# A change to a kernel

A Trainium2 kernel in raw Bass for eight cores. Each change is traced through the code before it is run; then its result is given, and at the end why.

## The inputs

From the reference program:

~~~python
D_MODEL = 1024
BATCH = 8
SEQ = 4096
DEPTH = 1
DEC_BATCH = 8
DEC_SEQ = 64
CHUNK = 64
HEAD_DIM = 64
SSM_WIDTH = D_MODEL // 2
SSM_HEADS = SSM_WIDTH // HEAD_DIM
SSM_GROUPS = 2
D_STATE = 128
CONV_W = 4
CONV_DIM = SSM_WIDTH + 2 * SSM_GROUPS * D_STATE
ATTN_WIDTH = D_MODEL - SSM_WIDTH
ATTN_HEADS = ATTN_WIDTH // HEAD_DIM
KV_HEADS = 2
Q_PER_KV = ATTN_HEADS // KV_HEADS
WINDOW = 128
WIN_CHUNKS = WINDOW // CHUNK
D_FF = 256 * math.ceil(8 * D_MODEL / (3 * 256))
IN_COLS = SSM_WIDTH + CONV_DIM + SSM_HEADS + ATTN_WIDTH + 2 * KV_HEADS * HEAD_DIM
V_COL_START = IN_COLS - KV_HEADS * HEAD_DIM
LN_EPS = 1e-5
RMS_EPS = 1e-5
DEEPNORM_ALPHA = (2.0 * DEPTH) ** 0.25
DEEPNORM_BETA = (8.0 * DEPTH) ** -0.25
def setup_inputs(seed: int = 0) -> dict:
    key = jax.random.key(seed)
    ks = jax.random.split(key, 24)
    f32 = jnp.float32
    def nrm(k, shape, scale):
        return scale * jax.random.normal(k, shape, f32)
    x_prompt = nrm(ks[0], (BATCH, SEQ, D_MODEL), 1.0)
    x_sample = nrm(ks[1], (DEC_BATCH, DEC_SEQ, D_MODEL), 1.0)
    state_conv = nrm(ks[2], (DEPTH, DEC_BATCH, CONV_W - 1, CONV_DIM), 1.0)
    state_ssm = nrm(ks[3], (DEPTH, DEC_BATCH, SSM_HEADS, HEAD_DIM, D_STATE), 0.1)
    cache_k = nrm(ks[4], (DEPTH, DEC_BATCH, WINDOW, KV_HEADS, HEAD_DIM), 1.0)
    cache_v = nrm(ks[5], (DEPTH, DEC_BATCH, WINDOW, KV_HEADS, HEAD_DIM), 1.0)
    w_in = nrm(ks[6], (DEPTH, D_MODEL, IN_COLS), D_MODEL ** -0.5)
    w_in = w_in * jnp.where(jnp.arange(IN_COLS) >= V_COL_START, DEEPNORM_BETA, 1.0).astype(f32)
    conv_w = nrm(ks[7], (DEPTH, CONV_W, CONV_DIM), CONV_W ** -0.5)
    conv_b = nrm(ks[8], (DEPTH, CONV_DIM), 0.01)
    dt0 = jnp.exp(jax.random.uniform(ks[9], (DEPTH, SSM_HEADS), f32, math.log(1e-3), math.log(1e-1)))
    dt_bias = dt0 + jnp.log(-jnp.expm1(-dt0))
    a_log = jnp.log(jax.random.uniform(ks[10], (DEPTH, SSM_HEADS), f32, 1.0, 16.0))
    d_skip = 1.0 + nrm(ks[11], (DEPTH, SSM_HEADS), 0.1)
    ssm_norm_w = 1.0 + nrm(ks[12], (DEPTH, SSM_WIDTH), 0.02)
    attn_sinks = nrm(ks[13], (DEPTH, ATTN_HEADS), 0.5)
    w_out = nrm(ks[14], (DEPTH, D_MODEL, D_MODEL), DEEPNORM_BETA * D_MODEL ** -0.5)
    ln1_g = 1.0 + nrm(ks[15], (DEPTH, D_MODEL), 0.02)
    ln1_b = nrm(ks[16], (DEPTH, D_MODEL), 0.02)
    w_gate = nrm(ks[17], (DEPTH, D_MODEL, D_FF), D_MODEL ** -0.5)
    w_up = nrm(ks[18], (DEPTH, D_MODEL, D_FF), D_MODEL ** -0.5)
    w_down = nrm(ks[19], (DEPTH, D_FF, D_MODEL), DEEPNORM_BETA * D_FF ** -0.5)
    ln2_g = 1.0 + nrm(ks[20], (DEPTH, D_MODEL), 0.02)
    ln2_b = nrm(ks[21], (DEPTH, D_MODEL), 0.02)
    return {'x_prompt': x_prompt, 'x_sample': x_sample, 'state_conv': state_conv, 'state_ssm': state_ssm,
            'cache_k': cache_k, 'cache_v': cache_v, 'w_in': w_in, 'conv_w': conv_w, 'conv_b': conv_b,
            'dt_bias': dt_bias, 'a_log': a_log, 'd_skip': d_skip, 'ssm_norm_w': ssm_norm_w,
            'attn_sinks': attn_sinks, 'w_out': w_out, 'ln1_g': ln1_g, 'ln1_b': ln1_b, 'w_gate': w_gate,
            'w_up': w_up, 'w_down': w_down, 'ln2_g': ln2_g, 'ln2_b': ln2_b}
~~~

## The kernel

This version passes the check below. Parts that the changes do not touch are left out, as marked.

~~~python
import numpy as np
import ml_dtypes
from contextlib import ExitStack
import concourse.bass as bass
import concourse.mybir as mybir
from concourse.bass_utils import run_bass_kernel_spmd
F32 = mybir.dt.float32
BF16 = mybir.dt.bfloat16
F32R = mybir.dt.float32r
AF = mybir.ActivationFunctionType
ALU = mybir.AluOpType
ALPHA = 2.0 ** 0.25
LN_EPS = 1e-5
RMS_EPS = 1e-5
IDF, TRI, MST, ONE, CW, CBI, DTB, ALOG, SNK, TOKM, MHALF = 0, 128, 256, 384, 512, 544, 552, 560, 568, 576, 577
G1C, B1C, DSK, WN, L1G, L1B, L2G, L2B, NCF = 584, 592, 600, 608, 1120, 2144, 3168, 4192, 5216
IDB, BIAS, NCB = 0, 128, 2176
NPC, RING = 43, 6
P_Z, P_Q, P_KV, P_X, P_G, P_D = 0, 2, 4, 5, 9, 31
def interleave(main, side, first=0):
    out, n, done = [], len(main) - first, 0
    for k, item in enumerate(main):
        out.append(item)
        if k >= first:
            due = len(side) * (k - first + 1) // n
            out += side[done:due]
            done = due
    return out + side[done:]
def build(NP=32):
    nc = bass.Bass("TRN2", target_bir_lowering=False)
    TALL = NP * 128
    NT = NP // 4 + 1
    LAST = NT - 1
    NB = [1] + [4] * (NP // 4)
    def g0(t):
        return 4 * t - 3 if t else 0
    def row0(t, b):
        return (4 * (t - 1) + b) * 128
    def din(name, shape, dt=F32):
        return nc.dram_tensor(name, shape, dt, kind="ExternalInput").ap()
    def dout(name, shape, dt=F32):
        return nc.dram_tensor(name, shape, dt, kind="ExternalOutput").ap()
# ... lines 43 to 47 left out
    cf_d = din("cf", [128, NCF])
# ... lines 49 to 63 left out
    wscr = nc.dram_tensor("wscr", [NPC, 128, 2048], BF16, kind="Internal").ap()
    wscr_v = [wscr[i].rearrange("p (k c) -> p k c", c=256) for i in range(NPC)]
    es = ExitStack()
    with es:
        def sb(name, shape, dt=F32):
            return es.enter_context(nc.sbuf_tensor("sb_" + name, shape, dt))
        def sem(name):
            return es.enter_context(nc.semaphore(name))
        cf = sb("cf", [128, NCF])
# ... lines 73 to 76 left out
        slots = [sb(f"slot{i}", [128, 8, 256], BF16) for i in range(RING)]
# ... lines 78 to 80 left out
        xb = hT[:].rearrange("p a b -> p (a b)").rearrange("p (b c) -> p b c", b=4)
# ... lines 82 to 88 left out
        def sample(*dims):
            n, o = int(np.prod(dims)), taken[0]
            taken[0] += n
            ap = free_b[:, o:o + n]
            return ap if len(dims) == 1 else ap.rearrange("p (a b) -> p a b", b=dims[1])
        decay_s = sample(2048).bitcast(F32).rearrange("p (h l) -> p h l", h=8)
        MT_s, xT_s, UPP_s, UQ_s = sample(8, 128), sample(8, 128), sample(8, 128), sample(4, 128)
# ... lines 96 to 99 left out
        UPP = sb("up", [128, 8, 512], BF16)
        UQ = sb("uq", [128, 4, 512], BF16)
        UZ = sb("uz", [128, 4, 512], BF16)
# ... lines 103 to 105 left out
        MT = [pre_ld[:, 1024 + 512 * i:1536 + 512 * i].bitcast(BF16).rearrange("p (h l) -> p h l", h=8)
              for i in range(2)]
        L_t = sb("L", [128, 8, 128])
        L = L_t[:]
# ... lines 110 to 117 left out
        halo = sb("halo", [128, 8, 3], BF16)
        halo_s = sb("halo_s", [128, 8, 3])
        S = sb("S", [128, 512])
        Sbf = sb("Sb", [128, 512], BF16)
        F1 = [sb(f"F1{i}", [128, 512]) for i in range(2)]
        acc = F1
# ... lines 124 to 128 left out
        PT = [xT[:, 2 * i:2 * i + 2, :] for i in range(2)]
# ... lines 130 to 142 left out
        def ln_small(k):
            return {n_: sb(f"{k}_{n_}", [128, w]) for n_, w in (("st", 12), ("mv", 2), ("ve", 1), ("rstd", 1), ("nmr", 1))}
        ln1 = [ln_small(f"l1{i}") for i in range(5)]
        ln2 = [ln_small(f"l2{i}") for i in range(5)]
        def ix(t, b):
            return b if t else 4
        def nd(t):
            return 5 if t == 1 else 4
        def rows(t, b):
            return hb[t % 2][b] if t else hbS
        def cols(b):
            return slice(b * 128, (b + 1) * 128)
        def x_of(t, kc, b):
            return xT[:, kc, cols(b)] if t else xT_s[:, kc, :]
        def up_of(t, c, b):
            return UPP[:, c, cols(b)] if t else UPP_s[:, c, :]
        def pre_of(t):
            return Upre if t else Upre_s
        def decay_of(t):
            return decay if t else decay_s
        def MT_of(t, par):
            return MT[par] if t else MT_s
        def e_of(t, k, b):
            n8 = nd(t if t else 1) * 8
            o = k * n8 + 8 * ix(t, b)
            return edt[:, o:o + 8]
        banks = [es.enter_context(nc.psum_tensor(f"bank{2 * i}", [128, 1024], F32)) for i in range(4)]
        def bank(k):
            return banks[k // 2][:, k % 2 * 512:(k % 2 + 1) * 512]
        def pair(k):
            return banks[k // 2][:]
        def cfc(off, n):
            return cf[:, off:off + n]
# ... lines 176 to 184 left out
            "pe_dn", "pe_ini", "pe_gus", "pe_hts"))
        act_ab, act_tap, act_silu, act_dt, act_edt, act_sb, act_sq, act_n1, act_n2, act_kvo = map(sem, (
            "act_ab", "act_tap", "act_silu", "act_dt", "act_edt", "act_sb", "act_sq", "act_n1", "act_n2", "act_kvo"))
        dve_init, dve_kvh, dve_hal, dve_halo, dve_cv, dve_dt, dve_dtA, dve_cum, dve_L, dve_xdt, dve_xdte, dve_MT = map(
            sem, ("dve_init", "dve_kvh", "dve_hal", "dve_halo", "dve_cv", "dve_dt", "dve_dtA", "dve_cum", "dve_L",
                  "dve_xdt", "dve_xdte", "dve_MT"))
        dve_S, dve_F1, dve_g, dve_gn, dve_den, dve_l1, dve_l2, dve_so, dve_hts, dve_zs = map(sem, (
            "dve_S", "dve_F1", "dve_g", "dve_gn", "dve_den", "dve_l1", "dve_l2", "dve_so", "dve_hts", "dve_zs"))
        pool_rms, pool_l1, pool_l2, pool_h, pool_y = map(sem, (
            "pool_rms", "pool_l1", "pool_l2", "pool_h", "pool_y"))
        d_cf, d_cb, d_halo, d_ini, d_out, d_tok, d_tail, d_so, d_wout, d_wdt = map(sem, (
            "d_cf", "d_cb", "d_halo", "d_ini", "d_out", "d_tok", "d_tail", "d_so", "d_wout", "d_wdt"))
        d_conv = [sem(f"d_conv{i}") for i in range(15)]
        d_first = [sem(f"d_first{i}") for i in range(P_G)]
        d_store = [sem(f"d_store{i}") for i in range(P_G)]
        d_xbs, d_xs, d_ys, d_rows = sem("d_xbs"), sem("d_xs"), sem("d_ys"), sem("d_rows")
# ... lines 201 to 204 left out
        def chunks(w):
            return 8 if w < P_D or (w - P_D) % 3 < 2 else 6
# ... lines 207 to 218 left out
                        if st == "st" and (tt, b) in ((0, 0), (LAST, 3)):
                            s_.append(("so", tt, 0))
                slots_.append(s_)
            return slots_
        def projections(t):
            out = [("kvh", t, 0)]
            tiles = [0, 1] if t == 1 else [t]
            for st, n in (("z", 2), ("q", 2), ("k", 1), ("v", 1), ("kvo", 1), ("hal", 1), ("x", 4)):
                for i in range(n):
                    out += [(st, u, i) for u in tiles if st != "kvo" or u in (0, LAST)]
                if st == "v":
                    out.append(("dt", t, 0))
            return out
        def norm2(t):
            return [(t, b) for b in range(4)] + ([(0, 0)] if t == 1 else [])
        ORDER = [("xb", 0, 0), ("xb", 1, 0), ("ini", 0, 0), ("xt", 0, 0)] + [("xt", 1, c) for c in range(4)]
        left = []
        for t in range(1, NT + 1):
            side = list(left)
            if t > 2:
                for n, (u, b) in enumerate(norm2(t - 2)):
                    side.insert(min(len(side), 2 * n + 1), ("la", u, b))
                side += [("lb", u, b) for u, b in norm2(t - 2)]
            if t > 1:
                side += [("ht", t - 1, c) for c in range(8)]
                if t == 2:
                    side += [("hts", 0, 0), ("ha", 0, 0)]
                side += [("ha", t - 1, 0)]
            proj = projections(t) if t < NT else []
            ORDER += interleave(proj, side, 1) if proj else side
            conv = []
            for u in ([0, 1] if t == 1 else [t] if t < NT else []):
                for c in range(9):
                    conv += [("cv", u, c)] if c < 8 else [("halo", u, 0)]
                    conv += [("cs", u, c - 1)] if c else []
            gu = [("gu", t - 1, i) for i in range(11)] if t > 1 else []
            ORDER += interleave(gu, conv) if gu else conv
            if t + 1 < NT:
                ORDER.append(("xb", t + 1, 0))
            dn = [("dn", t - 1, u) for u in range(4 * nd(t - 1))] if t > 1 else []
            xts = [("xt", t + 1, c) for c in range(4)] if t + 1 < NT else []
# ... lines 260 to 277 left out
            stage_count[item[0]] = stage_count.get(item[0], 0) + 1
            seq[item] = stage_count[item[0]]
        def no(st, t, i=0):
            return seq[(st, t, i)]
        LOADS, load_no, slot_sum = [], {}, []
        for it in range(1, NT + 1):
            for t, ws in ((it, range(P_G)), (it - 1, range(P_G, NPC))):
                if 1 <= t < NT:
                    for w in ws:
                        n = load_no[(t, w)] = len(LOADS)
                        LOADS.append((t, w))
                        slot_sum.append((slot_sum[n - RING] if n >= RING else 0) + 16 * (n >= P_G))
        def group(w):
            return ((w - P_G) // 2, 2) if w < P_D else (11 + (w - P_D) // 3, 3)
        def slot_of(t, w):
            return load_no[(max(t, 1), w)] % RING
        def piece_here(e, t, w):
            n = load_no[(max(t, 1), w)]
            if n < P_G:
                e.wait_ge(d_first[w], 16)
            else:
                e.wait_ge(d_slot[n % RING], slot_sum[n])
        def used(t, w):
            if w < 2:
                return pe_z, no("z", t, w)
            if w < 4:
                return pe_q, 2 * no("q", t, w - 2)
            if w == P_KV:
                if t in (1, LAST):
                    return pe_kvo, 1 if t == 1 else 2
                return pe_v, no("v", t)
            if w < P_G:
                return (pe_tail, 4 + w - P_X + 1) if t == LAST else (pe_x, 2 * no("x", t, w - P_X))
            if w < P_D:
                i, up = (w - P_G) // 2, (w - P_G) % 2
                return (pe_gus, 2 * i + 1 + up) if t == 1 else (pe_gu, 4 * no("gu", t, i) - 1 + up)
            return pe_dn, no("dn", t, (w - P_D) // 3 * nd(t) + nd(t) - 1)
        def kbs(gb):
            return [1] if gb == 1 else [0, 1]
        HN, n = {}, 0
        for st, t, i in ORDER:
# ... lines 319 to 324 left out
        EV, BK = {}, {}
        def ev_part(key, less):
            return EV[key][0], EV[key][1] - less
        def sp_program():
            e = nc.sync
            e.dma_start(out=cb[:], in_=cb_d[:, :]).then_inc(d_cb, 16)
            e.dma_start(out=cf[:, 0:L1G], in_=cf_d[:, 0:L1G]).then_inc(d_cf, 16)
            e.dma_start(out=halo_s[:].rearrange("p a b -> p (a b)"), in_=halo_d[:, :]).then_inc(d_halo, 16)
            e.dma_start(out=kvtok[:, 0:128], in_=ck_d[:, :]).then_inc(d_ini, 16)
            e.dma_start(out=kvtok[:, 128:256], in_=cv_d[:, :]).then_inc(d_ini, 16)
            e.dma_start(out=sbuf_s[:], in_=sinit_d[:, :]).then_inc(d_ini, 16)
            def load(n):
                t, w = LOADS[n]
                e.wait_ge(*used(*LOADS[n - RING]))
                if w < P_G:
                    e.wait_ge(d_store[w], 16)
                elif t == 1:
                    e.wait_ge(d_conv[group(w)[0]], 16 * group(w)[1])
                nk = chunks(w)
                e.dma_start(out=slots[n % RING][:, 0:nk, :], in_=wscr_v[w][:, 0:nk, :]).then_inc(d_slot[n % RING], 16)
            def store(w):
                piece_here(e, 1, w)
                e.dma_start(out=wscr_v[w], in_=slots[w % RING][:]).then_inc(d_store[w], 16)
            def load_x(t):
                for b in range(4):
                    if t >= 3:
                        e.wait_ge(d_y[t % 2][b], 16 * ((t - 1) // 2))
                    r0 = row0(t, b)
                    e.dma_start(out=hb[t % 2][b][:], in_=x_d[r0:r0 + 128, :]).then_inc(d_x[b], 16)
            for w in range(P_G):
                store(w)
            e.dma_start(out=hbS[0:64, :], in_=xs_d[:, :]).then_inc(d_xs, 16)
            load_x(1)
            e.dma_start(out=cf[:, L1G:], in_=cf_d[:, L1G:]).then_inc(d_rows, 16)
            for n in range(P_G, len(LOADS)):
                t, w = LOADS[n]
                if w == P_D and t + 1 < NT:
                    load_x(t + 1)
                load(n)
            e.wait_ge(d_out, 16 * 2)
            e.wait_ge(d_tok, 16 * 4)
            e.wait_ge(d_tail, 16 * 2)
            e.wait_ge(d_so, 16 * 2)
            e.wait_ge(d_ys, 16)
            for j in range(2):
                for b in range(4):
                    e.wait_ge(d_y[j][b], 16 * len(range(2 - j, NT, 2)))
        def pool_program():
            e = nc.gpsimd
            def convert(w):
                n = chunks(w) * 256
                e.dma_start(out=wscr[w][:, 0:n], in_=wp_d[w][:, 0:n]).then_inc(d_conv[group(w)[0]], 16)
            def rsqrt(var, s, mine, n):
                e.tensor_scalar(out=s["ve"][:], in0=var, scalar1=LN_EPS, scalar2=None, op0=ALU.add).then_inc(mine, 1)
                e.wait_ge(mine, n + 1)
                e.tensor_tensor(out=s["rstd"][:], in0=s["ve"][:], in1=mhalf, op=ALU.pow).then_inc(mine, 1)
                e.wait_ge(mine, n + 2)
                e.tensor_scalar(out=s["nmr"][:], in0=s["mv"][:, 0:1], scalar1=s["rstd"][:], scalar2=-1.0, op0=ALU.mult,
                                op1=ALU.mult).then_inc(mine, 1)
            def affine(dst, gcol, bcol, mine, n):
                e.tensor_tensor(out=dst[:], in0=dst[:], in1=cfc(gcol, 1024), op=ALU.mult).then_inc(mine, 1)
                e.wait_ge(mine, n + 1)
                e.tensor_tensor(out=dst[:], in0=dst[:], in1=cfc(bcol, 1024), op=ALU.add).then_inc(mine, 1)
            def load_cast(w):
                n = load_no[(1, w)]
                if n >= RING:
                    e.wait_ge(*used(1, LOADS[n - RING][1]))
                    e.wait_ge(d_store[LOADS[n - RING][1]], 16)
                e.dma_start(out=slots[n % RING][:].rearrange("p k c -> p (k c)"), in_=wp_d[w]).then_inc(d_first[w], 16)
            def load_rows(t):
                for b in range(4):
                    r0 = row0(t, b)
                    e.dma_start(out=xb[:, b, :], in_=x_d[r0:r0 + 128, :]).then_inc(d_xb[b], 16)
            l1n, l2n, hn, yn = [0], [0], [0], [0]
            for st, t, i in ORDER:
                gb = g0(t) + i
                if st == "xb":
                    if t == 0:
                        e.dma_start(out=xb_s[0:64, :], in_=xs_d[:, :]).then_inc(d_xbs, 16)
                        load_cast(0)
                    else:
                        if t > 2:
                            e.wait_ge(pe_gu, 4 * no("gu", t - 2, 10))
                        if t != 2:
                            load_rows(t)
                        if t == 1:
                            for w in range(1, RING):
                                load_cast(w)
                            e.dma_start(out=wdt[:].rearrange("p k c -> p (k c)"), in_=w_dt_d[:, :]).then_inc(d_wdt, 16)
                            for w in range(RING, P_G):
                                load_cast(w)
                            e.dma_start(out=wout[:].rearrange("p k c -> p (k c)"), in_=w_out_d[:, :]).then_inc(d_wout, 16)
                            e.wait_ge(pe_xt, no("xt", 1, 3))
                            load_rows(2)
                            for w in range(P_G, NPC):
                                convert(w)
                elif st == "kvo":
                    e.wait_ge(act_kvo, no("kvo", t))
                    if t == 0:
                        e.dma_start(out=ks_d[0:64, :], in_=ck_d[64:128, :]).then_inc(d_out, 16)
                        e.dma_start(out=vs_d[0:64, :], in_=cv_d[64:128, :]).then_inc(d_out, 16)
                        e.dma_start(out=ks_d[64:128, :], in_=kvtok[0:64, 0:128]).then_inc(d_tok, 16)
                        e.dma_start(out=vs_d[64:128, :], in_=kvtok[0:64, 128:256]).then_inc(d_tok, 16)
# ... lines 428 to 438 left out
                elif st == "oa":
                    e.wait_ge(dve_l1, 3 * no("oa", t, i))
                    rsqrt(ln1[ix(t, i)]["mv"][:, 1:2], ln1[ix(t, i)], pool_l1, l1n[0])
                    l1n[0] += 3
                elif st == "ha":
                    e.wait_ge(*((pe_ht, no("ht", t, 7)) if t else (pe_hts, 1)))
                    if t == 0:
                        e.wait_ge(d_rows, 16)
                    for b in range(NB[t]):
                        affine(rows(t, b), L1G, L1B, pool_h, hn[0])
                        hn[0] += 2
                elif st == "la":
                    e.wait_ge(dve_l2, 3 * no("la", t, i))
                    rsqrt(ln2[ix(t, i)]["mv"][:, 1:2], ln2[ix(t, i)], pool_l2, l2n[0])
                    l2n[0] += 3
# ... lines 454 to 463 left out
        def pe_program():
            e = nc.tensor
            def claim(ks, key, n=1):
                for k in ks:
                    if released[k]:
                        e.wait_ge(*released[k])
                emptied[ks[0]] += n
                for k in ks:
                    released[k] = (evac[ks[0]], emptied[ks[0]])
                EV[key], BK[key] = released[ks[0]], ks[0]
                return ks[0]
            rot = {"dense": 0, "pair": 0, "ht": 0, "dn": 0, "gu": 0}
            def dense(key, n=1):
                rot["dense"] += 1
                return bank(claim([rot["dense"] % 4], key, n))
            def two(key, n=1, tail_=False):
                rot["pair"] += 1
                k = 2 + 2 * (rot["pair"] % 3) if not tail_ else 4 + 2 * (rot["pair"] % 2)
                return claim([k, k + 1], key, n)
            e.wait_ge(d_cb, 16)
            for st, t, i in ORDER:
                nb, gb = (NB[t] if t < NT else 0), g0(t) + i
                T, par = nb * 128, gb % 2
                if st == "xt":
                    k = two(("xt", t, i))
                    pt = bank(k).bitcast(BF16)
                    if t == 0:
                        e.wait_ge(d_xbs, 16)
                        e.wait_ge(dve_init, 1)
                        for c in range(8):
                            m = e.transpose(pt[:, cols(c)], xb_s[:, cols(c)], ident_b)
# ... lines 495 to 498 left out
                            for b in range(4):
                                m = e.transpose(pt[:, cols(4 * c + b)], xb[:, b, cols(2 * i + c)], ident_b)
                    m.then_inc(pe_xt, 1)
                elif st == "ini":
                    e.wait_ge(d_ini, 48)
                    e.wait_ge(d_cf, 16)
                    pt = bank(two(("ini", 0), 2))
                    e.transpose(pt[:, 0:128], kvtok[:, 0:128], ident_f).then_inc(pe_ini, 1)
                    pt = bank(two(("ini", 1), 2))
                    for c in range(4):
                        m = e.transpose(pt[:, cols(c)], sbuf_s[:, cols(c)], ident_f)
                    m.then_inc(pe_ini, 1)
                elif st == "z":
                    if i == 0:
                        for c in range(nb):
                            e.wait_ge(*EV[("xt", t, c)])
                    piece_here(e, t, P_Z + i)
                    sl = slots[slot_of(t, P_Z + i)]
                    for b in range(0, nb, 2):
                        pt = dense(("z", t, i, b))
                        for bb in range(b, min(b + 2, nb)):
                            for kc in range(8):
                                m = e.matmul(pt[:, (bb - b) * 256:(bb - b + 1) * 256], x_of(t, kc, bb), sl[:, kc, :],
                                             start=kc == 0, stop=kc == 7)
                        m.then_inc(pe_z if b + 2 >= nb else pe_zh, 1)
                elif st in ("q", "x"):
                    w = (P_Q if st == "q" else P_X) + i
                    piece_here(e, t, w)
                    sl = slots[slot_of(t, w)]
                    for cc in range(2):
                        pt = dense((st, t, 2 * i + cc))
                        for kc in range(8):
                            m = e.matmul(pt[:, 0:T], sl[:, kc, cols(cc)], xT[:, kc, :] if t else xT_s[:, kc, :],
                                         start=kc == 0, stop=kc == 7)
# ... lines 533 to 567 left out
                elif st == "dtb":
# ... lines 569 to 572 left out
                    e.matmul(bank(k)[:, 0:n8], tri_f, d2, start=True, stop=True)
                    e.matmul(bank(k)[:, n8:2 * n8], ones_f, d2, start=True, stop=True).then_inc(pe_cum, 1)
                elif st == "sc":
                    b, g = i // 2, i % 2
                    gb = g0(t) + b
                    if b == 0:
                        e.wait_ge(dve_kvh, t + 1)
                        e.wait_ge(*EV[("k", t)])
                        for f in (2, 3):
                            e.wait_ge(*EV[("q", t, f)])
                    k = two(("sc", t, i))
                    for kb in kbs(gb):
                        pt = bank(k + kb)
# ... lines 586 to 605 left out
                elif st == "fa":
                    if i == 0:
                        e.wait_ge(act_silu, no("cs", max(t, 1), 7))
                    k = two(("fa", t, i), 3)
                    for c in range(4):
# ... lines 611 to 624 left out
                elif st == "ya":
# ... lines 626 to 634 left out
                    else:
                        e.wait_ge(*EV[("ini", 1)])
                    for g in range(2):
                        m = e.matmul(bank(k + 1)[:, g * 256:(g + 1) * 256], up_of(t, 6 + g, i),
# ... lines 639 to 648 left out
                elif st == "so":
                    e.wait_ge(*EV[("st", t, nb - 1)])
                    k = two(("so", t))
                    for c in range(4):
# ... lines 653 to 716 left out
                elif st == "dn":
                    dq, b = i // nd(t), i % nd(t)
                    if i == 0:
                        e.wait_ge(*EV[("gu", t, 21, 1)])
                        if t == 1:
                            e.wait_ge(*EV[("gus", 10)])
# ... lines 723 to 734 left out
        def act_program():
# ... lines 736 to 739 left out
            for st, t, i in ORDER:
                nb, gb = (NB[t] if t < NT else 0), g0(t) + i
                T, par = nb * 128, gb % 2
                if st == "xt" and i % 2 == 0:
                    e.wait_ge(pe_xt, no("xt", t, i))
                    pt = bank(BK[("xt", t, i)]).bitcast(BF16)
                    if t == 0:
                        e.copy(out=xT_s[:].rearrange("p c t -> p (c t)"), in_=pt).then_inc(EV[("xt", t, i)][0], 1)
                    else:
                        e.copy(out=xT[:, 2 * i:2 * i + 2, :].rearrange("p c t -> p (c t)"), in_=pt).then_inc(
                            EV[("xt", t, i)][0], 1)
                elif st == "ini":
                    e.wait_ge(*ev_part(("ini", 1), 1))
                    e.copy(out=Sbf[:], in_=bank(BK[("ini", 1)])).then_inc(EV[("ini", 1)][0], 1)
                elif st == "z":
                    if i == 0 and t > 1:
                        e.wait_ge(dve_g, g0(t))
                    for b in range(0, nb, 2):
                        nn = min(2, nb - b)
# ... lines 759 to 770 left out
                elif st == "q":
                    e.wait_ge(pe_q, 2 * no("q", t, i) - 1)
                    e.copy(out=UQ[:, 2 * i, :] if t else UQ_s[:, 2 * i, :],
                           in_=bank(BK[("q", t, 2 * i)])[:, 0:T]).then_inc(EV[("q", t, 2 * i)][0], 1)
                elif st == "k":
                    e.wait_ge(pe_k, no("k", t))
                    e.wait_ge(dve_kvh, t + 1)
                    for g in range(2):
                        gs = slice(g * 64, (g + 1) * 64)
                        e.copy(out=kT[gs, g, 128:640] if t else kT_s[gs, g, 128:256],
                               in_=bank(BK[("k", t)])[gs, 0:T]).then_inc(EV[("k", t)][0], 1)
                elif st == "kvo":
                    if t:
                        e.wait_ge(d_tok, 32)
                    else:
                        e.wait_ge(dve_kvh, 1)
                    e.wait_ge(pe_kvo, no("kvo", t))
                    e.copy(out=kvtok[:], in_=bank(BK[("kvo", t)])[:, 0:256]).then_inc(EV[("kvo", t)][0], 1)
                    e.wait_ge(*EV[("kvo", t)])
                    e.nop().then_inc(act_kvo, 1)
                elif st == "x":
                    if i == 0:
# ... lines 793 to 796 left out
                    if t in (0, LAST):
                        p0, tl = (96, tail) if t else (32, tail_s)
                        if t and i == 0:
                            e.wait_ge(dve_g, g0(t))
                        e.wait_ge(pe_tail, (4 if t else 0) + i + 1)
                        e.copy(out=tl[p0:p0 + 32, i * 256:(i + 1) * 256],
                               in_=bank(BK[("tail", t, i)])[p0:p0 + 32, 0:256]).then_inc(EV[("tail", t, i)][0], 1)
                        if i == 3:
                            e.wait_ge(*EV[("tail", t, i)])
                            e.dma_start(out=(convp_d if t else convs_d)[:, :],
                                        in_=tl[125:128, :] if t else tl[61:64, :]).then_inc(d_tail, 16)
                elif st == "cv":
                    a = i % 2
                    if i >= 2:
                        e.wait_ge(act_silu, no("cs", t, i - 2))
                    elif t == 1:
                        e.wait_ge(act_silu, no("cs", 0, 6 + i))
                    elif t > 1 and i == 0:
                        e.wait_ge(dve_gn, 2 * g0(t))
                    e.wait_ge(*EV[("x", t, i)])
                    e.activation(out=acc[a][:, 0:T], in_=pre_of(t)[:, i, 0:T], func=AF.Identity,
                                 bias=cf[:, CBI + i:CBI + i + 1],
                                 scale=cf[:, CW + i * 4:CW + i * 4 + 1]).then_inc(act_tap, 1)
                elif st == "cs":
                    e.wait_ge(dve_cv, 3 * no("cv", t, i))
                    if i == 0 and t > 1:
                        e.wait_ge(pe_st, g0(t))
                    e.activation(out=UPP[:, i, :] if t else UPP_s[:, i, :], in_=acc[i % 2][:, 0:T],
                                 func=AF.Silu).then_inc(act_silu, 1)
                elif st == "dta":
                    n = no("dta", t)
                    e.wait_ge(dve_dt, 3 * n - 2)
                    e.activation(out=dtl[:, 0:nd(t), :], in_=dtw[:, 0:nd(t), :], func=AF.Exp,
                                 scale=-1.0).then_inc(act_dt, 1)
# ... lines 831 to 863 left out
                elif st == "st" and t or st == "so":
                    if st == "so":
                        e.wait_ge(dve_so, no("so", t))
                        e.dma_start(out=(ssmp_d if t else ssms_d)[:, :], in_=sbuf_s[:]).then_inc(d_so, 16)
                        if t:
# ... lines 869 to 871 left out
                    else:
                        e.wait_ge(dve_zs, 1)
                    e.wait_ge(pe_ya, gb + 1)
                    e.copy(out=Sbf[:], in_=S[:]).then_inc(act_sb, 1)
                elif st == "bb":
                    e.wait_ge(dve_g, gb + 1)
                    if gb > 1:
                        e.wait_ge(pool_rms, 2 * (gb - 1))
# ... lines 880 to 899 left out
                elif st == "gu":
                    for jj in range(2):
                        j = 2 * i + jj
                        e.wait_ge(pe_gu, 4 * no("gu", t, i) - 3 + 2 * jj)
                        if j >= 2:
                            e.wait_ge(*EV[("gu", t, j - 2, 1)])
                        else:
                            e.wait_ge(dve_g, g0(t + 1))
                            if t + 1 == LAST and j == 0:
                                e.wait_ge(d_tail, 32)
                        e.activation(out=sg[jj], in_=bank(BK[("gu", t, j, 0)]), func=AF.Silu).then_inc(
                            EV[("gu", t, j, 0)][0], 1)
                    if t == 1:
# ... lines 913 to 922 left out
        def dve_program():
# ... lines 924 to 934 left out
            e.memset(kT_s[:], 0.0)
            e.drain().then_inc(dve_init, 1)
            h3 = lambda x_: x_.rearrange("p (h d) -> p h d", h=8)
            l1n, l2n = [0], [0]
            def stats(src, s, mine, n):
                for hh in range(2):
                    e.bn_stats(out=s["st"][:, hh * 6:(hh + 1) * 6], in_=src[:, hh * 512:(hh + 1) * 512]).then_inc(mine, 1)
                e.wait_ge(mine, n + 2)
                e.bn_aggr(out=s["mv"][:], in_=s["st"][:]).then_inc(mine, 1)
            for st, t, i in ORDER:
                nb, gb = (NB[t] if t < NT else 0), g0(t) + i
                T, par = nb * 128, gb % 2
                if st == "xt" and i % 2 == 1:
                    e.wait_ge(pe_xt, no("xt", t, i))
                    e.tensor_copy(out=xT[:, 2 * i:2 * i + 2, :].rearrange("p c t -> p (c t)"),
                                  in_=bank(BK[("xt", t, i)]).bitcast(BF16)).then_inc(EV[("xt", t, i)][0], 1)
                elif st == "kvh":
                    if t > 1:
                        e.wait_ge(pe_pv, g0(t))
                        e.tensor_copy(out=kT[:, :, 0:128], in_=kT[:, :, 512:640])
                        e.tensor_copy(out=Vt[:, 0, :, 0:64], in_=Vt[:, 4, :, 0:64])
                    e.drain().then_inc(dve_kvh, 1)
                elif st == "ini":
                    e.wait_ge(pe_ini, 1)
                    for g in range(2):
                        gs = slice(g * 64, (g + 1) * 64)
                        e.tensor_copy(out=kT_s[gs, g, 0:128],
                                      in_=bank(BK[("ini", 0)])[gs, 0:128]).then_inc(EV[("ini", 0)][0], 1)
                    e.tensor_copy(out=Vt_s[:, 0, :, 0:64], in_=kvtok[:, 128:256].rearrange("p (g d) -> p g d", g=2))
                    e.wait_ge(pe_ini, 2)
                    e.tensor_copy(out=S[:], in_=bank(BK[("ini", 1)])).then_inc(EV[("ini", 1)][0], 1)
                    e.drain().then_inc(dve_kvh, 1)
                elif st == "q":
                    f = 2 * i + 1
                    e.wait_ge(pe_q, 2 * no("q", t, i))
                    e.tensor_copy(out=UQ[:, f, :] if t else UQ_s[:, f, :], in_=bank(BK[("q", t, f)])[:, 0:T]).then_inc(
                        EV[("q", t, f)][0], 1)
                elif st == "v":
# ... lines 973 to 976 left out
                elif st == "dt":
# ... lines 978 to 981 left out
                    e.tensor_tensor(out=dtpre[:, 0:n_, :],
                                    in0=bank(BK[("dt", t)])[:, 0:n_ * 8].rearrange("p (b h) -> p b h", h=8),
                                    in1=cfc(DTB, 8).unsqueeze(1).broadcast_to([128, n_, 8]),
                                    op=ALU.add).then_inc(EV[("dt", t)][0], 1)
                    e.wait_ge(*EV[("dt", t)])
                    e.scalar_tensor_tensor(out=dtw[:, 0:n_, :], in0=dtpre[:, 0:n_, :], scalar=-1.0,
                                           in1=dtpre[:, 0:n_, :], op0=ALU.mult, op1=ALU.max).then_inc(dve_dt, 1)
                elif st == "hal":
                    if t == 0:
                        e.wait_ge(d_halo, 16)
                    if t > 1:
                        e.wait_ge(pe_ya, g0(t))
                    e.tensor_copy(out=pre_of(t)[:, :, 0:3], in_=halo[:] if t else halo_s[:]).then_inc(dve_hal, 1)
                elif st == "x":
                    e.wait_ge(pe_x, 2 * no("x", t, i))
                    e.tensor_copy(out=pre_of(t)[:, 2 * i + 1, 3:3 + T],
                                  in_=bank(BK[("x", t, 2 * i + 1)])[:, 0:T]).then_inc(EV[("x", t, 2 * i + 1)][0], 1)
                elif st == "cv":
                    n, a = 3 * (no("cv", t, i) - 1), i % 2
                    e.wait_ge(act_tap, no("cv", t, i))
                    for k in range(1, 4):
                        if k > 1:
                            e.wait_ge(dve_cv, n + k - 1)
                        e.scalar_tensor_tensor(out=acc[a][:, 0:T], in0=pre_of(t)[:, i, k:k + T],
                                               scalar=cf[:, CW + i * 4 + k:CW + i * 4 + k + 1], in1=acc[a][:, 0:T],
                                               op0=ALU.mult, op1=ALU.add).then_inc(dve_cv, 1)
                elif st == "halo":
                    if 0 < t < LAST:
                        e.tensor_copy(out=halo[:], in_=Upre[:, :, T:T + 3]).then_inc(dve_halo, 1)
                    else:
                        e.nop().then_inc(dve_halo, 1)
# ... lines 1013 to 1096 left out
                    e.tensor_tensor(out=S[:], in0=bank(BK[("st", t, i)]), in1=S[:], op=ALU.add).then_inc(
                        EV[("st", t, i)][0], 1)
# ... lines 1099 to 1167 left out
                        e.tensor_tensor(out=act_b[:, j, :], in0=sg[jj], in1=bank(BK[("gu", t, j, 1)]),
                                        op=ALU.mult).then_inc(EV[("gu", t, j, 1)][0], 1)
# ... lines 1170 to 1195 left out
    cf = np.zeros((128, NCF), np.float32)
# ... lines 1197 to 1225 left out
    def cut(a):
        return a.reshape(-1, 128, 256).transpose(1, 0, 2).reshape(128, -1)
# ... lines 1228 to 1241 left out
_NC_CACHE = {}
def _run(NP, x_prompt, x_sample, state_conv, state_ssm, cache_k, cache_v, w_in, conv_w, conv_b, dt_bias,
# ... lines 1244 to 1246 left out
    cf, cb = _consts()
# ... lines 1248 to 1279 left out
    R = res.results
    def ssm(a):
        return np.asarray(a, f).reshape(128, 4, 128).transpose(1, 0, 2).reshape(8, 64, 128)
# ... lines 1283 to 1293 left out
def kernel(**inputs):
    inputs = {k: np.asarray(v) for k, v in inputs.items()}
    NP = inputs["x_prompt"].shape[1] // 128
    return _run(NP, **inputs)
~~~

## The check

Each version is built for the chip and then run in the instruction-level simulator with its race detector on. The run must end, and the outputs must be finite and agree with the reference within bounds. A version can fail by a data race, a semaphore race, a deadlock, NaN or inf, wrong values, a read of memory that it has not written, or a refusal by the build. The simulator fills memory that was never written with NaN and refuses most reads of bytes that still belong to an earlier tile.

## Change 1, to the kernel above

~~~diff
--- before.py
+++ after.py
@@ -17,6 +17,7 @@
 IDB, BIAS, NCB = 0, 128, 2176
 NPC, RING = 43, 6
 P_Z, P_Q, P_KV, P_X, P_G, P_D = 0, 2, 4, 5, 9, 31
+FIRST = (5, 6, 7, 8, 4, 2, 3, 0, 1)
 def interleave(main, side, first=0):
     out, n, done = [], len(main) - first, 0
     for k, item in enumerate(main):
@@ -222,16 +223,29 @@
             return slots_
         def projections(t):
             out = [("kvh", t, 0)]
-            tiles = [0, 1] if t == 1 else [t]
-            for st, n in (("z", 2), ("q", 2), ("k", 1), ("v", 1), ("kvo", 1), ("hal", 1), ("x", 4)):
+            for st, n in (("z", 2), ("q", 2), ("k", 1), ("v", 1), ("dt", 1), ("kvo", 1), ("hal", 1), ("x", 4)):
+                if st != "kvo" or t == LAST:
+                    out += [(st, t, i) for i in range(n)]
+            return out
+        def first_projections():
+            out = [("kvh", 1, 0), ("hal", 0, 0), ("hal", 1, 0)]
+            before_ = []
+            for i in range(4):
+                out += [("x", 0, i), ("x", 1, i)]
+                for u in (0, 1):
+                    for c in (2 * i, 2 * i + 1):
+                        out += [("cv", u, c)] + [("cs",) + p for p in before_]
+                        before_ = [(u, c)]
+            out += [("halo", 0, 0), ("halo", 1, 0)] + [("cs",) + p for p in before_]
+            for st, n in (("k", 1), ("v", 1), ("dt", 1), ("kvo", 1), ("q", 2), ("z", 2)):
                 for i in range(n):
-                    out += [(st, u, i) for u in tiles if st != "kvo" or u in (0, LAST)]
-                if st == "v":
-                    out.append(("dt", t, 0))
+                    out += [(st, u, i) for u in (0, 1) if (st, u) not in (("kvo", 1), ("dt", 0))]
+                if st == "kvo":
+                    out.append(("ini", 0, 0))
             return out
         def norm2(t):
             return [(t, b) for b in range(4)] + ([(0, 0)] if t == 1 else [])
-        ORDER = [("xb", 0, 0), ("xb", 1, 0), ("ini", 0, 0), ("xt", 0, 0)] + [("xt", 1, c) for c in range(4)]
+        ORDER = [("xb", 0, 0), ("xb", 1, 0), ("xt", 0, 0)] + [("xt", 1, c) for c in range(4)]
         left = []
         for t in range(1, NT + 1):
             side = list(left)
@@ -244,13 +258,13 @@
                 if t == 2:
                     side += [("hts", 0, 0), ("ha", 0, 0)]
                 side += [("ha", t - 1, 0)]
-            proj = projections(t) if t < NT else []
+            proj = first_projections() if t == 1 else projections(t) if t < NT else []
             ORDER += interleave(proj, side, 1) if proj else side
             conv = []
-            for u in ([0, 1] if t == 1 else [t] if t < NT else []):
+            if 1 < t < NT:
                 for c in range(9):
-                    conv += [("cv", u, c)] if c < 8 else [("halo", u, 0)]
-                    conv += [("cs", u, c - 1)] if c else []
+                    conv += [("cv", t, c)] if c < 8 else [("halo", t, 0)]
+                    conv += [("cs", t, c - 1)] if c else []
             gu = [("gu", t - 1, i) for i in range(11)] if t > 1 else []
             ORDER += interleave(gu, conv) if gu else conv
             if t + 1 < NT:
@@ -281,20 +295,20 @@
             return seq[(st, t, i)]
         LOADS, load_no, slot_sum = [], {}, []
         for it in range(1, NT + 1):
-            for t, ws in ((it, range(P_G)), (it - 1, range(P_G, NPC))):
+            for t, ws in ((it, range(P_G) if it > 1 else FIRST), (it - 1, range(P_G, NPC))):
                 if 1 <= t < NT:
                     for w in ws:
                         n = load_no[(t, w)] = len(LOADS)
                         LOADS.append((t, w))
-                        slot_sum.append((slot_sum[n - RING] if n >= RING else 0) + 16 * (n >= P_G))
+                        slot_sum.append((slot_sum[n - RING] if n >= RING else 0) + 16 * (n >= P_G + RING))
         def group(w):
             return ((w - P_G) // 2, 2) if w < P_D else (11 + (w - P_D) // 3, 3)
         def slot_of(t, w):
             return load_no[(max(t, 1), w)] % RING
         def piece_here(e, t, w):
             n = load_no[(max(t, 1), w)]
-            if n < P_G:
-                e.wait_ge(d_first[w], 16)
+            if n < P_G + RING:
+                e.wait_ge(d_first[w], 16 if n < P_G else 32)
             else:
                 e.wait_ge(d_slot[n % RING], slot_sum[n])
         def used(t, w):
@@ -344,20 +358,21 @@
                 e.dma_start(out=slots[n % RING][:, 0:nk, :], in_=wscr_v[w][:, 0:nk, :]).then_inc(d_slot[n % RING], 16)
             def store(w):
                 piece_here(e, 1, w)
-                e.dma_start(out=wscr_v[w], in_=slots[w % RING][:]).then_inc(d_store[w], 16)
+                e.dma_start(out=wscr_v[w], in_=slots[slot_of(1, w)][:]).then_inc(d_store[w], 16)
             def load_x(t):
                 for b in range(4):
                     if t >= 3:
                         e.wait_ge(d_y[t % 2][b], 16 * ((t - 1) // 2))
                     r0 = row0(t, b)
                     e.dma_start(out=hb[t % 2][b][:], in_=x_d[r0:r0 + 128, :]).then_inc(d_x[b], 16)
-            for w in range(P_G):
+            for w in FIRST:
                 store(w)
             e.dma_start(out=hbS[0:64, :], in_=xs_d[:, :]).then_inc(d_xs, 16)
             load_x(1)
-            e.dma_start(out=cf[:, L1G:], in_=cf_d[:, L1G:]).then_inc(d_rows, 16)
-            for n in range(P_G, len(LOADS)):
+            for n in range(P_G + RING, len(LOADS)):
                 t, w = LOADS[n]
+                if (t, w) == (1, P_G + 4):
+                    e.dma_start(out=cf[:, L1G:], in_=cf_d[:, L1G:]).then_inc(d_rows, 16)
                 if w == P_D and t + 1 < NT:
                     load_x(t + 1)
                 load(n)
@@ -391,6 +406,12 @@
                     e.wait_ge(*used(1, LOADS[n - RING][1]))
                     e.wait_ge(d_store[LOADS[n - RING][1]], 16)
                 e.dma_start(out=slots[n % RING][:].rearrange("p k c -> p (k c)"), in_=wp_d[w]).then_inc(d_first[w], 16)
+            def load_again(n):
+                w, old = LOADS[n][1], LOADS[n - RING][1]
+                e.wait_ge(*used(1, old))
+                e.wait_ge(d_store[old], 16)
+                e.wait_ge(d_store[w], 16)
+                e.dma_start(out=slots[n % RING][:], in_=wscr_v[w]).then_inc(d_first[w], 16)
             def load_rows(t):
                 for b in range(4):
                     r0 = row0(t, b)
@@ -401,23 +422,30 @@
                 if st == "xb":
                     if t == 0:
                         e.dma_start(out=xb_s[0:64, :], in_=xs_d[:, :]).then_inc(d_xbs, 16)
-                        load_cast(0)
+                        load_cast(FIRST[0])
                     else:
                         if t > 2:
                             e.wait_ge(pe_gu, 4 * no("gu", t - 2, 10))
                         if t != 2:
                             load_rows(t)
                         if t == 1:
-                            for w in range(1, RING):
+                            for w in FIRST[1:RING]:
                                 load_cast(w)
                             e.dma_start(out=wdt[:].rearrange("p k c -> p (k c)"), in_=w_dt_d[:, :]).then_inc(d_wdt, 16)
-                            for w in range(RING, P_G):
+                            for w in FIRST[RING:]:
                                 load_cast(w)
                             e.dma_start(out=wout[:].rearrange("p k c -> p (k c)"), in_=w_out_d[:, :]).then_inc(d_wout, 16)
                             e.wait_ge(pe_xt, no("xt", 1, 3))
                             load_rows(2)
-                            for w in range(P_G, NPC):
+                            for w in range(P_G, P_G + 10):
                                 convert(w)
+                            for n in range(P_G, P_G + RING):
+                                load_again(n)
+                            for w in range(P_G + 10, P_D):
+                                convert(w)
+                elif st == "gu" and t == 1:
+                    for w in range(P_D + i, P_D + i + 1) if i < 10 else range(P_D + 10, NPC):
+                        convert(w)
                 elif st == "kvo":
                     e.wait_ge(act_kvo, no("kvo", t))
                     if t == 0:
@@ -509,7 +537,7 @@
                         m = e.transpose(pt[:, cols(c)], sbuf_s[:, cols(c)], ident_f)
                     m.then_inc(pe_ini, 1)
                 elif st == "z":
-                    if i == 0:
+                    if i == 0 and t > 1:
                         for c in range(nb):
                             e.wait_ge(*EV[("xt", t, c)])
                     piece_here(e, t, P_Z + i)
@@ -523,6 +551,9 @@
                         m.then_inc(pe_z if b + 2 >= nb else pe_zh, 1)
                 elif st in ("q", "x"):
                     w = (P_Q if st == "q" else P_X) + i
+                    if st == "x" and i == 0 and t < 2:
+                        for c in range(nb):
+                            e.wait_ge(*EV[("xt", t, c)])
                     piece_here(e, t, w)
                     sl = slots[slot_of(t, w)]
                     for cc in range(2):
@@ -806,12 +837,11 @@
                             e.dma_start(out=(convp_d if t else convs_d)[:, :],
                                         in_=tl[125:128, :] if t else tl[61:64, :]).then_inc(d_tail, 16)
                 elif st == "cv":
-                    a = i % 2
-                    if i >= 2:
-                        e.wait_ge(act_silu, no("cs", t, i - 2))
-                    elif t == 1:
-                        e.wait_ge(act_silu, no("cs", 0, 6 + i))
-                    elif t > 1 and i == 0:
+                    n = no("cv", t, i)
+                    a = (n - 1) % 2
+                    if n > 2:
+                        e.wait_ge(act_silu, n - 2)
+                    if t > 1 and i == 0:
                         e.wait_ge(dve_gn, 2 * g0(t))
                     e.wait_ge(*EV[("x", t, i)])
                     e.activation(out=acc[a][:, 0:T], in_=pre_of(t)[:, i, 0:T], func=AF.Identity,
@@ -821,7 +851,7 @@
                     e.wait_ge(dve_cv, 3 * no("cv", t, i))
                     if i == 0 and t > 1:
                         e.wait_ge(pe_st, g0(t))
-                    e.activation(out=UPP[:, i, :] if t else UPP_s[:, i, :], in_=acc[i % 2][:, 0:T],
+                    e.activation(out=UPP[:, i, :] if t else UPP_s[:, i, :], in_=acc[(no("cs", t, i) - 1) % 2][:, 0:T],
                                  func=AF.Silu).then_inc(act_silu, 1)
                 elif st == "dta":
                     n = no("dta", t)
@@ -997,7 +1027,7 @@
                     e.tensor_copy(out=pre_of(t)[:, 2 * i + 1, 3:3 + T],
                                   in_=bank(BK[("x", t, 2 * i + 1)])[:, 0:T]).then_inc(EV[("x", t, 2 * i + 1)][0], 1)
                 elif st == "cv":
-                    n, a = 3 * (no("cv", t, i) - 1), i % 2
+                    n, a = 3 * (no("cv", t, i) - 1), (no("cv", t, i) - 1) % 2
                     e.wait_ge(act_tap, no("cv", t, i))
                     for k in range(1, 4):
                         if k > 1:
~~~

### Trace

**Step 1: the hunks in order.**
- `FIRST` sets the order of tile 1's pieces.
- `first_projections` reorders x/conv/k/v/dt/kvo/q/z for t = 0, 1. It moves `("ini",0,0)` from the front of `ORDER` to after `kvo`.
- The conv list skips tiles 0 and 1.
- `LOADS`, `slot_sum`, `piece_here`: n = 9..14 now count on `d_first` to 32.
- SP: `store` uses `slot_of`; loads start at n = 15; `d_rows` moves to (1, 13).
- Pool: `load_again` for n = 9..14; down-piece conversions move to `gu`, t = 1.
- PE: the wait on `xt` moves from z to x for t < 2.
- ACT and DVE: `acc` is chosen by running conv number.

**Step 2: ring contents.** n = 0..8 are tile 1's pieces 5,6,7,8,4,2,3,0,1. n = 9..17 are (2,0)..(2,8), and n = 18..51 are (1,9)..(1,42). `load_again(9)` takes w = 0 into slot 3, whose old piece is LOADS[3] = 8. It waits `used(1, 8)` = `pe_x` 16, since x(1,3) is the eighth x, then `d_store[8]` and `d_store[0]`. `load_again(14)` takes w = 5 into slot 2 with old piece 1; it waits `pe_z` for z(1,1). The tail use of piece 8 for tile 0 goes with x(0,3), earlier on PE, and matmuls complete in program order. Every reuse has its reader wait and its store wait. Could a wait for `d_first[w]` 16 be met by the second transfer? `e.wait_ge(d_store[w], 16)` puts that transfer behind the full first one, so no.

**Step 3: SP and slot sums.** For n = 15, slot 3, `slot_sum` is 0 + 16 and SP's increment is the first on `d_slot[3]`. For n = 21 it is 32. The counts agree. The `d_rows` load comes before n = 22, which is issued after n = 21's wait on LOADS[15] = (2,6). Pool's `ha` of t = 0 waits for it, but no printed line makes x(2,1) wait on that `ha`. Conversions of 9..18 precede `load_again`; the down pieces are converted at `gu` of tile 1, ahead of `dn` in `ORDER`. No cycle is visible here.

**Step 4: conv numbering.** The order is cv(0,0), cv(0,1), cs(0,0), cv(1,0), cs(0,1), and so on; cs follows the same sequence as cv, one item later. For n = 3, cv(1,0) uses `acc[0]` after `act_silu` 1, the cs that read `acc[0]`. The middle trip n = 9 waits for 7. At n = 16, `acc[1]` waits for 14. DVE uses the same index. In tile 2, n = 17 gives `acc[0]`, equal to the old i % 2. `fa` waits for cs(1,7) = 16, the last cs. This closes.

**Step 5: moved xt wait.** x(0,0) waits EV of xt(0,0), and x(1,0) waits all four of tile 1. PE executes k, v, q and z of those tiles later, so the wait covers them.

**Step 6: who increments `dve_kvh`?** DVE does so twice in this phase: `kvh` and `ini`, each by `e.drain().then_inc(dve_kvh, 1)`. Before, `ini` gave 1 and `kvh(1)` gave 2. Now `kvh(1)` is first and gives 1; `ini` gives 2. The waits remain `e.wait_ge(dve_kvh, t + 1)` on ACT in `k`, and 1 in `kvo` of t = 0.

**Step 7: can kvo(0) overwrite `kvtok` before `ini` reads it?** ACT's `kvo` branch waits only for 1, already met by `kvh(1)`. But ACT executes k(1) earlier, and that waits for `dve_kvh` 2, which follows DVE's read of `kvtok` and both `pe_ini` increments. So this overwrite is ordered behind `ini`, through the wait in k(1). The same applies to `sc` of t = 0: its wait for 1 proves nothing about `ini`, but EV of q(0,3) comes from DVE after the drain of `ini`.

**Step 8: can k(1) ever get its 2?** The phase is ordered k(0), k(1), v(0), v(1), dt(1), kvo(0), ini. ACT stops at k(1) until DVE has finished `ini`. DVE's `ini` waits `pe_ini` 1 and 2. PE raises these only after it has issued k, v, dt and kvo and claimed two bank pairs. The question is therefore whether PE can get that far while ACT has not emptied k(1)'s bank.

**Step 9: the banks.** `dense` increments, then takes `rot % 4`. The x stages take 16 dense banks, or 20 if the four tails of tile 0 are dense too; both are multiples of 4. With k dense, k(0) takes bank 1 and k(1) bank 2. If v and dt are dense with one bank each, v(0) takes 3, v(1) takes 0, dt takes 1 and kvo takes 2. The claim for kvo waits on `released[2]`, the evacuation of k(1). The allocation lines for k, v, dt, kvo and the tails are left out, so this count is conditional.

**Step 10: the pairs.** The printed `two` calls before `ini` are the five `xt` stages, so `rot["pair"]` becomes 6 for `ini` 0: k = 2 + 2 * (6 % 3) = 2, which is banks 2 and 3. If no unseen stage has used `two`, `ini` 0 claims bank 2, last owned by k(1) or by kvo(0), both emptied by ACT at or after k(1). If instead the four tails used `two`, the counter would be 10 and 11 and the pairs 4 and 6; then the dense claim of kvo in step 9 still meets bank 2. Two independent routes thus lead to the same blocked bank.

**Step 11: the cycle.** ACT k(1) waits for DVE `ini`. DVE `ini` waits for PE's transpose. PE waits in its claim for bank 2, whose release is the two increments on `EV[("k", 1)]` by ACT's own copies in k(1). ACT executes in order, so a later stage cannot release it. Pool is meanwhile in `load_again` waiting for z(1,1), and SP waits for tile 2; neither increments `dve_kvh`. The printed lines show no other increment of it before tile 2's `kvh`, which is behind `ini` on DVE.

**Step 12: forecast.** The ring reload, conv parity and moved waits close. The semaphore whose two increments changed places does not: k(1) now depends on a stage after it in `ORDER`, and bank reuse closes the circle under the natural allocations. The remaining doubt is in the unseen bank choices. No access before that point is found unordered, so the forecast is a stop with ACT, DVE and PE waiting on one another in the first tile's projections.

Verdict before the run: it deadlocks (chance of passing: 9 in 100).

### Result

The version deadlocked.

~~~text
DeadlockException: Deadlock detected!
simulate(): machine quiescent with 5 timeline(s) still parked — deadlock:
  Core 0: DVE waits for PE, PE waits for ACT, ACT waits for DVE.
  Core 0: DVE is stuck at I-17646 (EventSemaphore, just before kernel.py:991): pe_ini (Sem131) is 0 and must be >= 1. PE I-414 (Matmult, kernel.py:534) would add 1, but comes 13 instructions after I-401, where PE is stuck; 1 more instruction would add to it.
  Core 0: PE is stuck at I-401 (EventSemaphore, just before kernel.py:587): bank2_emptied (Sem102) is 6 and must be >= 8. ACT I-15397 (TensorCopy, kernel.py:811) would add 1, but comes 1 instruction after I-15396, where ACT is stuck; 219 more instructions would add to it.
  Core 0: ACT is stuck at I-15396 (EventSemaphore, just before kernel.py:811): dve_kvh (Sem145) is 1 and must be >= 2. DVE I-17652 (Drain, just before kernel.py:1000) would add 1, but comes 6 instructions after I-17646, where DVE is stuck; 7 more instructions would add to it.
  Core 0: SP is stuck at I-13503 (EventSemaphore, just before kernel.py:358): pe_z (Sem109) is 0 and must be >= 5. PE I-506 (Matmult, kernel.py:549) would add 1, but comes 105 instructions after I-401, where PE is stuck; 17 more instructions would add to it.
  Core 0: PL is stuck at I-14359 (EventSemaphore, just before kernel.py:414): pe_kvo (Sem114) is 0 and must be >= 1. PE I-409 (Matmult, kernel.py:587) would add 1, but comes 8 instructions after I-401, where PE is stuck; 1 more instruction would add to it.
~~~

## Trying a fix

Steps 8 to 11 found it: ACT I-15396 in k(1) wants `dve_kvh` 2 and has 1, DVE wants `pe_ini` 1, and PE I-401 wants `bank2_emptied` 8 with 6. To be tried is `ini` ahead of k; after `kvo`, its `kvtok` reads also come too late. `kvo` and `sc` of t = 0 must count 2.

~~~diff
--- before.py
+++ after.py
@@ -237,10 +237,8 @@
                         out += [("cv", u, c)] + [("cs",) + p for p in before_]
                         before_ = [(u, c)]
-            out += [("halo", 0, 0), ("halo", 1, 0)] + [("cs",) + p for p in before_]
+            out += [("halo", 0, 0), ("halo", 1, 0)] + [("cs",) + p for p in before_] + [("ini", 0, 0)]
             for st, n in (("k", 1), ("v", 1), ("dt", 1), ("kvo", 1), ("q", 2), ("z", 2)):
                 for i in range(n):
                     out += [(st, u, i) for u in (0, 1) if (st, u) not in (("kvo", 1), ("dt", 0))]
-                if st == "kvo":
-                    out.append(("ini", 0, 0))
             return out
         def norm2(t):
@@ -608,5 +606,5 @@
                     gb = g0(t) + b
                     if b == 0:
-                        e.wait_ge(dve_kvh, t + 1)
+                        e.wait_ge(dve_kvh, max(t, 1) + 1)
                         e.wait_ge(*EV[("k", t)])
                         for f in (2, 3):
@@ -815,5 +813,5 @@
                         e.wait_ge(d_tok, 32)
                     else:
-                        e.wait_ge(dve_kvh, 1)
+                        e.wait_ge(dve_kvh, 2)
                     e.wait_ge(pe_kvo, no("kvo", t))
                     e.copy(out=kvtok[:], in_=bank(BK[("kvo", t)])[:, 0:256]).then_inc(EV[("kvo", t)][0], 1)
~~~

PE now claims the `ini` pairs while their last owners are `xt`, x or tail stages, whose evacuation needs no `dve_kvh` 2. DVE can then raise the count before ACT needs it in k(1), and `kvtok` is read before `kvo` of t = 0 overwrites it. Neither rotation counter changes its sequence. The explicit counts of 2 name the event they need. The risk is a second fault in left-out stages, hidden so far because the run stopped early. Chance of passing: 71 in 100.

The patched version passed the check.

The run confirms that the cycle is gone; the patched version was not run on a chip. The patch cures the fault and keeps the new order of pieces, but k, v and dt now stand behind `ini` and its loads. "`kvo` and `sc` of t = 0 must count 2" is false: k(1)'s wait and EV of q(0,3) already order them. "come too late" is false of the failing version by step 7. `ini` after `dt`, with a lower count in k(1) and the count of 2 kept in `kvo`, looks like another place by the printed lines; it was not run.

## Why change 1 failed

Before the change `ini` stood at the front of `ORDER`, so both increments of `dve_kvh` came before any k stage, and no bank that `ini` claimed waited for a k or `kvo` copy.

The code decides the rule: an in-order engine must not wait for an increment that depends on its own later instructions. A chip would hang as well: ACT is strict FIFO by the Trainium skill's TensorE and PSUM pages, and the waits are explicit.

The trace in hindsight. The forecast was right, and the patched version's pass bears it out. Steps 8, 9 and 11 decided it.

Step 11 is false in "Pool is meanwhile in `load_again` waiting for z(1,1)": Pool is in `load_again(10)`, whose old piece is LOADS[4] = 4, hence `pe_kvo` 1. Step 8's "claimed two bank pairs" holds for the second `pe_ini` increment; the first needs one.

Steps 9 and 10 rested on left-out allocations. The count 6 settles them, likely: one from xt(1,1), four from x and one tail, so the tails are dense. By step 10 the first pair of `ini` is then banks 2 and 3, and with `ini` behind `kvo` a wait in kvo(0) for `ini` would itself close a circle, and without that wait, lowering k(1)'s count alone would let `kvo` overwrite `kvtok` before `ini` reads it, since the first claim of `ini` waits for that very copy. SP's `pe_z` 5 is z(2,0), as step 11's tile 2 says.

To carry over. When a stage that increments a shared counting semaphore is moved in the issue order, recount which increment meets each threshold, and check that no in-order engine now waits for a stage that needs something, such as a PSUM bank, that only the engine's own later instructions release.
